# A change to a kernel

A Trainium2 kernel in raw Bass. Each change is traced through the code before it is run; then its result is given, and at the end why.

## The inputs

From the reference program:

~~~python
D_MODEL = 1024
BATCH = 1
SEQ = 256
DEPTH = 1
N_META = 16
EPS = 1e-6
MLA_HEADS = 8
Q_LORA = 384
KV_LORA = 256
QK_NOPE = 64
QK_ROPE = 32
V_DIM = 64
ROPE_BASE = 10000.0
Q_BLOCK = 128
LRU_WIDTH = D_MODEL
LRU_BLOCKS = 8
LRU_BW = LRU_WIDTH // LRU_BLOCKS
CONV_WIDTH = 4
LRU_C = 8.0
N_EXPERTS = 32
TOP_K = 4
D_FF = D_MODEL
SWIGLU_ALPHA = 1.702
SWIGLU_LIMIT = 7.0
EXPERT_BLOCK = 128
OFF_CQ = 0
OFF_CKV = OFF_CQ + Q_LORA
OFF_KR = OFF_CKV + KV_LORA
OFF_RX = OFF_KR + QK_ROPE
OFF_RG = OFF_RX + LRU_WIDTH
OFF_GATE = OFF_RG + LRU_WIDTH
D_IN = OFF_GATE + 2 * D_MODEL
kernel_name = 'hybrid_mla_rglru_moe_meta'
_drawn_inputs = setup_inputs
def setup_inputs(seed: int = 0) -> dict:
    key = jax.random.key(seed)
    ks = jax.random.split(key, 32)
    f32 = jnp.float32
    def nrm(k, shape, scale):
        return jax.random.normal(k, shape, f32) * scale
    def gain(k, shape):
        return 1.0 + 0.01 * jax.random.normal(k, shape, f32)
    L = DEPTH
    a0 = jax.random.uniform(ks[13], (L, LRU_WIDTH), f32, 0.9, 0.999)
    return {
        'x': nrm(ks[0], (BATCH, SEQ, D_MODEL), 1.0),
        'meta_tokens': nrm(ks[1], (N_META, D_MODEL), 1.0),
        'norm_mix_g': gain(ks[2], (L, D_MODEL)),
        'w_in': nrm(ks[3], (L, D_MODEL, D_IN), D_MODEL ** -0.5),
        'b_gate': nrm(ks[4], (L, 2 * D_MODEL), 0.02),
        'q_norm_g': gain(ks[5], (L, Q_LORA)),
        'w_uq': nrm(ks[6], (L, Q_LORA, MLA_HEADS * (QK_NOPE + QK_ROPE)), Q_LORA ** -0.5),
        'kv_norm_g': gain(ks[7], (L, KV_LORA)),
        'w_ukv': nrm(ks[8], (L, KV_LORA, MLA_HEADS * (QK_NOPE + V_DIM)), KV_LORA ** -0.5),
        'w_ao': nrm(ks[9], (L, MLA_HEADS * V_DIM, D_MODEL), (MLA_HEADS * V_DIM) ** -0.5),
        'conv_w': nrm(ks[10], (L, CONV_WIDTH, LRU_WIDTH), CONV_WIDTH ** -0.5),
        'conv_b': nrm(ks[11], (L, LRU_WIDTH), 0.02),
        'w_rg_a': nrm(ks[12], (L, LRU_BLOCKS, LRU_BW, LRU_BW), LRU_BW ** -0.5),
        'b_rg_a': nrm(ks[14], (L, LRU_WIDTH), 0.02),
        'w_rg_x': nrm(ks[15], (L, LRU_BLOCKS, LRU_BW, LRU_BW), LRU_BW ** -0.5),
        'b_rg_x': nrm(ks[16], (L, LRU_WIDTH), 0.02),
        'rg_lambda': jnp.log(a0) - jnp.log1p(-a0),
        'w_ro': nrm(ks[17], (L, LRU_WIDTH, D_MODEL), LRU_WIDTH ** -0.5),
        'w_out': nrm(ks[18], (L, D_MODEL, D_MODEL), D_MODEL ** -0.5),
        'norm_ffn_g': gain(ks[19], (L, D_MODEL)),
        'w_router': nrm(ks[20], (L, D_MODEL, N_EXPERTS), D_MODEL ** -0.5),
        'b_router': nrm(ks[21], (L, N_EXPERTS), 0.01),
        'w_up': nrm(ks[22], (L, N_EXPERTS, D_MODEL, 2 * D_FF), D_MODEL ** -0.5),
        'b_up': nrm(ks[23], (L, N_EXPERTS, 2 * D_FF), 0.02),
        'w_down': nrm(ks[24], (L, N_EXPERTS, D_FF, D_MODEL), D_FF ** -0.5),
        'b_down': nrm(ks[25], (L, N_EXPERTS, D_MODEL), 0.02),
        'norm_final_g': gain(ks[26], (D_MODEL,)),
    }
def setup_inputs(seed=0):
    import zlib
    import numpy as np
    out = dict(_drawn_inputs(seed))
    spreads = {}
    factors = {'b_gate': 3.245,
     'q_norm_g': 4.503,
     'kv_norm_g': 3.686,
     'b_rg_a': 33.802,
     'b_rg_x': 13.977,
     'b_up': 5.218,
     'b_down': 20.99,
     'norm_final_g': 176.431,
     'conv_b': 3.084,
     'norm_ffn_g': 3.097,
     'b_router': 4.33}
    for name, (base, spread) in spreads.items():
        noise = np.random.default_rng([zlib.crc32(name.encode()), seed]).standard_normal(out[name].shape)
        drawn = base * np.exp(spread * noise) if base else spread * noise
        out[name] = __import__('jax').numpy.asarray(drawn.astype(out[name].dtype))
    for name, factor in factors.items():
        out[name] = (out[name] * factor).astype(out[name].dtype)
    return out
~~~

## The kernel

This version passes the check below. Parts that the changes do not touch are left out, as marked.

~~~python
import math
from contextlib import ExitStack
import numpy as np
import concourse.bass as bass
from concourse import mybir
F32 = mybir.dt.float32
I32 = mybir.dt.int32
ALU = mybir.AluOpType
ACT = mybir.ActivationFunctionType
AX_X = mybir.AxisListType.X
P = 128
D = 1024
N_META = 16
SEQ = 256
T = SEQ + N_META
EPS = 1e-6
HEADS = 8
Q_LORA, KV_LORA = 384, 256
# ... lines 19 to 30 left out
OFF_RX = OFF_KR + ROPE
OFF_RG = OFF_RX + D
OFF_GATE = OFF_RG + D
KT = D // P
QT = Q_LORA // P
KVT = KV_LORA // P
TT = SEQ // P
# ... lines 38 to 43 left out
SLOTS = 16
SLOT = 2048
# ... lines 46 to 50 left out
SPAN = 2
# ... lines 52 to 62 left out
NVEC = _n
CA = {}
_n = 0
for _name, _w in (("ones", 128), ("ident", 128), ("mask", 272), ("rot", 32), ("cos", T), ("sin", T), ("head", 2), ("fold", 32)):
    CA[_name] = (_n, _n + _w)
    _n += _w
NCA = _n
# ... lines 70 to 100 left out
def mixer_loads():
    loads = [("in", 0, 256), ("in", 256, 256), ("in", 512, 160), ("in", OFF_RX, 256), ("in", OFF_RG, 256),
# ... lines 103 to 141 stand in the diff
            return ctx.enter_context(nc.sbuf_tensor(name, shape, dt))
        def sem(name):
            return ctx.enter_context(nc.semaphore(name))
        ring = sb("ring", [P, SLOTS, SLOT])
        ca = sb("ca", [P, NCA])
        vec = sb("vec", [P, NVEC])
        small = sb("small", [P, 160])
        WORK = 22944
        SPARE = 32
        work = sb("work", [P, WORK])
        ps = ctx.enter_context(nc.psum_tensor("ps", [P, 8, 512], F32))
        at = [0]
        def view(n, start=None):
            a = at[0] if start is None else start
            if start is None:
                at[0] += n
            assert a + n <= WORK, (a, n)
            return work[:, a:a + n]
        xnT = view(KT * T).rearrange("p (k t) -> p k t", k=KT)
# ... lines 161 to 178 left out
        gel_at = at[0]
        gel = view(KT * SEQ).rearrange("p (k t) -> p k t", k=KT)
# ... lines 181 to 183 left out
        S = view(2 * 2 * KEYS, gel_at + KT * SEQ + 128).rearrange("p (k c t) -> p k c t", k=2, c=2)
        ckvm = view(KVT * 4 * N_META, gel_at + KT * SEQ).rearrange("p (k v c j) -> p k v c j", k=KVT, v=2, c=2)
        xT = view(KT * T, rg_at).rearrange("p (k t) -> p k t", k=KT)
# ... lines 187 to 193 left out
        q_at = KT * T
# ... lines 195 to 199 left out
        mT = view(KT * SEQ, rg_at).rearrange("p (k t) -> p k t", k=KT)
        UNIT = SPAN * SLOT
        LATE = SPARE + 4 * UNIT
# ... lines 203 to 210 left out
        y = view(512, LATE + 3584)
        bup = view(512, LATE + 4096)
# ... lines 213 to 219 stand in the diff
        wr = view(KT * E, LATE + 5760).rearrange("p (k e) -> p k e", k=KT)
        rank = view(TT * E, LATE + 5760).rearrange("p (i e) -> p i e", i=TT)
# ... lines 222 to 226 left out
        lg = lgs[:, :, TOP_K:]
        brt = view(E, LATE + 6344)
# ... lines 229 to 246 stand in the diff
        topless = view(TT * (TOP_K + E), SPARE + 2 * UNIT + D).rearrange("p (i e) -> p i e", i=TT)
        late_ca = CA["mask"][0]
# ... lines 249 to 267 left out
        ident = ca[:, slice(*CA["ident"])]
# ... lines 269 to 289 left out
        hbg = col(16)
# ... lines 291 to 308 left out
        slot_loaded = [sem(f"slot_loaded{s}") for s in range(SLOTS)]
        unit_loaded = [sem(f"unit{r}_loaded") for r in range(2 * UNITS_E)]
        pair_loaded = [sem(f"pair{q}_loaded") for q in range(UNITS_E)]
        weights_used = sem("weights_used")
# ... lines 313 to 316 left out
        moe_in, bdn_in, gfin_in = (
            sem(n) for n in ("moe_in", "bdn_in", "gfin_in"))
        dve_chain = sem("dve_chain")
# ... lines 320 to 326 left out
        proj_done, proj_read, lora_sq, lora_sum, lora_var = (
            sem(n) for n in ("proj_done", "proj_read", "lora_sq", "lora_sum", "lora_var"))
# ... lines 329 to 332 left out
        probsT_done, probsT_ready, attn_done, attn_ready = (
            sem(n) for n in ("probsT_done", "probsT_ready", "attn_done", "attn_ready"))
        conv_ready, gelu_arg, gelu_tanh, gelu_free, lru_tanh = (
            sem(n) for n in ("conv_ready", "gelu_arg", "gelu_tanh", "gelu_free", "lru_tanh"))
        lru_arg, lru_sqrt, recurrence_done = (
            sem(n) for n in ("lru_arg", "lru_sqrt", "recurrence_done"))
        branch_done, branch_read, h_half, h_sumsq = (
# ... lines 340 to 345 stand in the diff
            sem(n) for n in ("wr_ready", "hT_done", "hT_ready", "hT_ready2", "logits_done"))
        mask_ready, gexp_done, pos_done, logT_done, logT_ready, gate_ready = (
            sem(n) for n in ("mask_ready", "gexp_done", "pos_done", "logT_done", "logT_ready", "gate_ready"))
        gateT_done, flag_ready, pick_ready, route_ready = (
            sem(n) for n in ("gateT_done", "flag_ready", "pick_ready", "route_ready"))
# ... lines 351 to 361 left out
        block = ctx.enter_context(nc.Block())
        jobs = []
        jobs += [("cq", i) for i in range(QT)] + [("ckv", i) for i in range(KVT)] + [("kr", 0)]
        jobs += [("rx", 0), ("rx", 1), ("rg", 0), ("rg", 1)]
        jobs += [("q", t) for t in range(6)] + [("k", g) for g in range(HEADS // 2)] + [("v", i) for i in range(3)]
        jobs += [("ra", 0), ("ra", 1), ("ri", 0), ("ri", 1)]
# ... lines 368 to 378 stand in the diff
        def _(spe):
            spe.dma_start(vec[:, :], vec_in[:, :]).then_inc(vec_in_s, 16)
            for c in range(4):
                q = SLOT // 4
                spe.dma_start(ring[:, 0, q * c:q * c + q], w_mix[0, :, q * c:q * c + q]).then_inc(head_in[c], 16)
            for n, (kind, a, w) in enumerate(LOADS):
# ... lines 385 to 390 stand in the diff
                used = load_width(kind, w)
                spe.dma_start(ring[:, s, 0:used], w_mix[n, :, 0:used]).then_inc(slot_loaded[s], 16)
                if n == 5:
                    for k in range(TT):
                        spe.dma_start(X[:, k, :], x_in[0, P * k:P * k + P, :]).then_inc(x_in_s, 16)
            def fetch(n, c):
                r = UNITS_E * (n % 2) + c
                spe.dma_start(RING[r], w_exp[n, c // 2, :, UNIT * (c % 2):UNIT * (c % 2) + UNIT]).then_inc(unit_loaded[r], 16)
            def fetch_half(n, c, h):
                r = UNITS_E * (n % 2) + c
# ... lines 401 to 417 stand in the diff
            for h in range(4):
                spe.wait_ge(weights_used, M0 - 4 + h + 1)
                fetch_half(1, 2 + h // SPAN, h % SPAN)
            fetch_half(1, 4, 1)
            spe.wait_ge(xn2_ready, TT + 1)
# ... lines 423 to 477 left out
        def _(pe):
            owed = [0]
            def settle(ins):
                if owed[0]:
                    ins.then_inc(weights_used, owed[0])
                    owed[0] = 0
            def slot_of(n):
# ... lines 485 to 491 stand in the diff
            for n, (kind, a, w) in enumerate(LOADS):
                load_at[(kind, a)] = n
            def begin(job):
                n = JOB[job]
                if n >= 3:
                    pe.wait_ge(proj_read, n - 2)
# ... lines 498 to 502 left out
            def project(job, c, width, lo, hi, part=0, last=False, rows=xnT):
                n, o, w = in_cols(c)
                wait_load(n)
                b = begin(job)
                wv = ring[:, slot_of(n), 0:KT * w].rearrange("p (k n) -> p k n", k=KT)
                for k in range(KT):
                    ins = nc.tensor.matmul(ps[part:part + width, b, 0:hi - lo], wv[:, k, o:o + width],
                                           rows[:, k, lo:hi], start=(k == 0), stop=(k == KT - 1))
                    if k == 0:
                        settle(ins)
                ins.then_inc(proj_done, 1)
                if last:
                    owed[0] += 1
# ... lines 516 to 529 left out
            wv = wslot(load_at[("in", 0)], KT)
# ... lines 531 to 556 left out
            wv = ring[:, slot_of(n), 0:KT * w].rearrange("p (k n) -> p k n", k=KT)
# ... lines 558 to 630 left out
            def attention_step(s):
                if s < NU:
                    if s == 0:
                        pe.wait_ge(rope_ready, 5)
                        pe.wait_ge(proj_read, JOB[("v", 2)] + 1)
                    if s >= 1:
                        pe.wait_ge(scores_read, s)
                    for c in range(2):
                        h = 2 * s + c
                        for b in range(TT):
                            ins = nc.tensor.matmul(ps[:, 4 + c, KEYS_AT[b]], qh[0:QD, h, P * b:P * b + P],
                                                   kh[0:QD, h, 0:N_META + P * (b + 1)], start=True, stop=True)
                    ins.then_inc(scores_done, 1)
                if s >= 2:
                    r = s - 2
                    pe.wait_ge(probsT_ready, r + 1)
                    if r >= 1:
                        pe.wait_ge(attn_ready, r)
                    o = ps[:, 3, 0:SEQ]
                    nc.tensor.matmul(o, vmeta[:, P * r:P * r + P], PTm.rearrange("p b q -> p (b q)"),
                                     start=True, stop=False, skip_group_check=True)
                    for t in range(TT):
                        for c in range(2):
                            h = 2 * r + c
                            ins = nc.tensor.matmul(o[VD * c:VD * c + VD, P * t:SEQ], vtok[:, t, VD * h:VD * h + VD],
                                                   PT[:, c, SEQ * t:SEQ + P * t], start=False, stop=(t == TT - 1),
                                                   skip_group_check=True)
                    ins.then_inc(attn_done, 1)
                if 1 <= s <= NU:
                    r = s - 1
                    pe.wait_ge(probs_ready, r + 1)
                    if r >= 1:
                        pe.wait_ge(probsT_ready, r)
                    for c in range(2):
                        for j, at in enumerate((N_META, KEYS0 + N_META, KEYS0 + N_META + P)):
                            nc.tensor.transpose(ps[:, 6 + c, P * j:P * j + P], S[:, r % 2, c, at:at + P], ident)
                    for b in range(TT):
                        ins = nc.tensor.transpose(ps[0:2 * N_META, 6 + b, 3 * P:4 * P],
                                                  Sm[:, r % 2, b, :, :].rearrange("p c j -> p (c j)"), ident)
                    ins.then_inc(probsT_done, 1)
            def lru_gates(p):
                n = load_at[("gates", 2 * p)]
                wait_load(n)
                wv = ring[:, slot_of(n), 0:4 * P].rearrange("p (g k n) -> p g k n", g=2, k=2)
# ... lines 675 to 695 left out
            def branch_begin():
                d = n_out[0]
                n_out[0] += 1
                if d == 0:
                    pe.wait_ge(attn_ready, NU)
# ... lines 701 to 735 stand in the diff
                        ins = nc.tensor.matmul(ps[:, b, 0:SEQ], wv[:, k, P * i:P * i + P], oT[:, k, :],
                                               start=(k == 0), stop=(k == 3))
                        if k == 0:
# ... lines 739 to 744 stand in the diff
                    ins = nc.tensor.transpose(ps[:, 4 + 2 * i + c, P * (k % 4):P * (k % 4) + P],
                                              X[:, i, P * k:P * k + P], ident)
# ... lines 747 to 754 left out
                ins.then_inc(logT_done, 1)
# ... lines 756 to 778 stand in the diff
            pe.wait_ge(msum_ready, 4)
            product(2, m21_22, w11, 0, 2)
            turn_h(0, 0)
            product(2, m21_22, w11, 2, 4).then_inc(weights_used, 1)
# ... lines 783 to 1029 left out
            wv = part(10, 3).rearrange("p (k n) -> p k n", k=2)
# ... lines 1031 to 1041 left out
            with pe.If(over > 0):
                with pe.Fori(0, BLOCKS - 1) as j:
                    with pe.Fori(0, E) as e:
# ... lines 1045 to 1057 left out
                        pe.wait_ge(gpickT_ready, n)
                        down(n, again)
# ... lines 1060 to 1065 stand in the diff
                act.dma_start(xT[:, 2 * c:2 * c + 2, :], xT_in[:, 2 * c:2 * c + 2, :]).then_inc(xT_in_s[c], 16)
            act.wait_ge(consts_set, 1)
            nc.scalar.activation(dummy[:, 0:1], dummy[:, 0:1], ACT.Exp)
            act.wait_ge(softplus_in, 1)
            nc.scalar.activation(sp[:, 0:8], sp[:, 0:8], ACT.Exp, scale=-1.0).then_inc(sp_exp, 1)
# ... lines 1071 to 1077 left out
            def read(job):
                n = JOB[job]
                kind, i = job
# ... lines 1081 to 1115 left out
                elif kind == "ra":
                    if i >= 2:
                        act.wait_ge(recurrence_done, i // 2)
# ... lines 1119 to 1136 stand in the diff
                    r = s - 2
                    act.wait_ge(attn_done, r + 1)
                    nc.scalar.activation(oT[:, r, :], ps[:, 3, 0:SEQ], ACT.Copy).then_inc(attn_ready, 1)
# ... lines 1140 to 1143 left out
            def attention_exp(s):
# ... lines 1145 to 1147 left out
                for b in range(TT):
                    for c in range(2):
                        j = 4 * (s % 2) + 2 * b + c
                        rows = S[:, s % 2, c, KEYS_AT[b]]
                        ins = nc.scalar.activation(rows, rows, ACT.Exp, bias=nmx[:, j:j + 1], accum_out=sm[:, j:j + 1])
# ... lines 1153 to 1175 stand in the diff
                nc.scalar.activation(ug, ug, ACT.Tanh, scale=GELU_C).then_inc(gelu_tanh, 1)
            def decay(p):
                if p == 0:
                    act.wait_ge(hc_ready, 1)
                act.wait_ge(proj_read, JOB[("ra", 2 * p + 1)] + 1)
                for k in range(2):
                    i = 2 * p + k
                    nc.scalar.activation(av[:, k, :], tr[:, k, :], ACT.Exp, bias=hc[:, i:i + 1], scale=hc[:, i:i + 1])
                    nc.scalar.activation(th[:, k, :], tr[:, k, :], ACT.Tanh, bias=nhc[:, i:i + 1],
                                         scale=nhc[:, i:i + 1])
                    ins = nc.scalar.activation(tr[:, k, :], tr[:, k, :], ACT.Exp, bias=hc2[:, i:i + 1],
                                               scale=hc2[:, i:i + 1])
                ins.then_inc(lru_tanh, 1)
            def input_scale(p):
                act.wait_ge(lru_arg, p + 1)
                nc.scalar.activation(th, th, ACT.Sqrt, scale=0.25).then_inc(lru_sqrt, 1)
            for job in jobs:
# ... lines 1193 to 1200 left out
                if job[0] == "ri" and job[1] % 2 == 1:
                    decay(job[1] // 2)
                    if job[1] > 1:
                        gelu(job[1] // 2)
# ... lines 1205 to 1212 stand in the diff
                                     ACT.Copy).then_inc(hT_ready, 1)
            def read_logT(i):
# ... lines 1215 to 1340 left out
        def _(dve):
            chain = [0]
            def link(ins):
                chain[0] += 1
                ins.then_inc(dve_chain, 1)
                dve.wait_ge(dve_chain, chain[0])
# ... lines 1347 to 1363 left out
            V.tensor_scalar(hbg, vec[:, VEC_AT["b_gate"]:VEC_AT["b_gate"] + 16], 0.5, None, ALU.mult)
# ... lines 1365 to 1505 left out
            def attention_step(s):
                if s < NU:
# ... lines 1508 to 1528 stand in the diff
                if kind == "rx":
                    if i % 2 == 0 and i > 2:
# ... lines 1531 to 1533 left out
                    conv(i)
                if job in step_after:
# ... lines 1536 to 1560 stand in the diff
                at_slot = slot_id.rearrange("p (i u t) -> p i u t", i=1, u=2).broadcast_to([P, TT, 2, CAP])
                wanted = posm[:, :, bass.ds(n, 2)].rearrange("p i (u t) -> p i u t", t=1).broadcast_to([P, TT, 2, CAP])
# ... lines 1563 to 1586 left out
                return V.scalar_tensor_tensor(out=xi, in0=ps[:, bank, :], scalar=scale, in1=xi, op0=ALU.mult, op1=ALU.add)
            def copy_hT(i, done):
# ... lines 1589 to 1595 stand in the diff
             .then_inc(sel0_ready, 1)
            V.memset(lgs[:, :, 0:TOP_K], -MASKED)
            dve.wait_ge(x_in_s, 16 * TT)
            dve.wait_ge(product_done, 1)
# ... lines 1600 to 1611 left out
            dve.wait_ge(weights_used, M0 - 2)
            add_half(0, 0, 1, 0.5).then_inc(h_half, 1)
            dve.wait_ge(h_sumsq, 1)
            V.tensor_scalar(ss2[:, 0:1], ss2[:, 0:1], 1.0 / D, EPS, ALU.mult, ALU.add).then_inc(h_var, 1)
            dve.wait_ge(h_std, 1)
            link(V.reciprocal(rs2[:, 0:1], rs2[:, 0:1]))
# ... lines 1618 to 1623 stand in the diff
            dve.wait_ge(weights_used, M0)
# ... lines 1625 to 1665 left out
            def activation(n, used):
                dve.wait_ge(weights_used, used)
                V.tensor_scalar(hg, ps[:, 0, :], LIMIT, None, ALU.min).then_inc(glu_ready, 1)
                V.tensor_scalar(hl, ps[:, 1, :], LIMIT, -LIMIT, ALU.min, ALU.max).then_inc(hidden_read, 1)
                dve.wait_ge(hidden_read, n + 1)
                V.scalar_tensor_tensor(out=hl, in0=hl, scalar=1.0, in1=hg, op0=ALU.add, op1=ALU.mult)\
                 .then_inc(lin_ready, 1)
                dve.wait_ge(lin_ready, n + 1)
                dve.wait_ge(sig_done, n + 1)
                V.tensor_tensor(hl, hl, sg, ALU.mult).then_inc(act_ready, 1)
# ... lines 1676 to 1730 left out
            V.reciprocal(rsf[:, 1:2], rsf[:, 1:2]).then_inc(f_rs, 1)
# ... lines 1732 to 1738 stand in the diff
    from concourse.bass_utils import run_bass_kernel_spmd as _run
# ... lines 1740 to 1761 left out
~~~

## The check

Each version is built for the chip and then run in the instruction-level simulator with its race detector on. The run must end, and the outputs must be finite and agree with the reference within bounds. A version can fail by a data race, a semaphore race, a deadlock, NaN or inf, wrong values, a read of memory that it has not written, or a refusal by the build. The simulator fills memory that was never written with NaN and refuses most reads of bytes that still belong to an earlier tile. The race detector takes semaphore waits and drains, with what follows from them, as order. Queue order serves between TensorE's matmuls and transposes, except in the row-tile case below; on another engine it does not order a compute instruction's write after an earlier compute instruction's read, whatever the distance. It also counts as data races, when nothing orders them, two engines on one PSUM bank and 32-partition quadrant, reads included; two matmuls from different row tiles of one tiling mode into one bank and quadrant; and two Pool instructions in which different Q7 cores both read or both write the same 16 partitions, the cores being counted from each operand's start partition. A wait on an engine's compute instruction covers its earlier compute instructions. Most reads of SBUF or PSUM bytes last written under another tensor's name are refused, padding included.

## Change 1, to the kernel above

~~~diff
--- before.py
+++ after.py
@@ -103,39 +103,47 @@
              ("uq", 0, 384), ("uq", 384, 384), ("ukv", 0, 1024), ("gates", 0, 2)]
     for p in range(1, 4):
         loads += [("in", OFF_RX + 256 * p, 256), ("in", OFF_RG + 256 * p, 256), ("gates", 2 * p, 2)]
-    loads += [("in", OFF_GATE + D + 256 * p, 256) for p in range(4)]
-    loads += [("ro", 256 * p, 256) for p in range(4)]
-    for h in range(2):
-        loads += [("in", OFF_GATE + 512 * h, 256), ("in", OFF_GATE + 512 * h + 256, 256), ("ao", 512 * h, 512)]
+    loads += [("in", OFF_GATE + 256 * p, 256) for p in range(4)]
+    loads += [("ao", 512 * h, 512) for h in range(2)]
+    for g, kind in enumerate(("gr", "ro")):
+        loads += [(kind, 0, 512), ("sum", 2 * g, 0), (kind, 1, 512), (kind, 2, 512), ("sum", 2 * g + 1, 0), (kind, 3, 512)]
     loads += [("out", n, 512) for n in range(4)]
     return loads
-OUT_BLOCKS = ((1, 1), (1, 0), (0, 0), (0, 1))
+TOKEN_BLOCKS = ((0, 0), (0, 1), (1, 1), (1, 0))
+BLOCKS_OF = {"gr": TOKEN_BLOCKS, "ro": TOKEN_BLOCKS, "out": ((1, 1), (1, 0), (0, 0), (0, 1))}
 LOADS = mixer_loads()
 M0 = len(LOADS)
-MIX_LANDINGS = [len(range(s, M0, SLOTS)) - (s == 0) for s in range(SLOTS)]
+LOAD_AT = {(kind, a): n for n, (kind, a, w) in enumerate(LOADS)}
+def landings(n):
+    return sum(1 for j in range(n % SLOTS, n + 1, SLOTS) if j and LOADS[j][0] != "sum")
+MIX_LANDINGS = [landings(M0 - SLOTS + (s - M0) % SLOTS) for s in range(SLOTS)]
 def load_width(kind, w):
-    return {"in": KT * w, "ro": KT * w, "uq": QT * w, "ukv": KVT * w, "ao": 4 * w, "out": 4 * w, "gates": 4 * P}[kind]
+    return {"in": KT * w, "gr": 4 * w, "ro": 4 * w, "sum": 0, "uq": QT * w, "ukv": KVT * w, "ao": 4 * w, "out": 4 * w, "gates": 4 * P}[kind]
 def pack_mixer(g):
     packed = np.zeros((M0, P, SLOT), np.float32)
     for n, (kind, a, w) in enumerate(LOADS):
+        if kind == "sum":
+            continue
         if kind == "gates":
             both = np.stack([g["w_rg_a"][0, a:a + w], g["w_rg_x"][0, a:a + w]], axis=0)
             flat = both.transpose(2, 0, 1, 3)
         else:
-            m = g[{"in": "w_in", "ro": "w_ro", "uq": "w_uq", "ukv": "w_ukv", "ao": "w_ao", "out": "w_out"}[kind]][0]
+            m = g[{"in": "w_in", "gr": "w_in", "ro": "w_ro", "uq": "w_uq", "ukv": "w_ukv", "ao": "w_ao", "out": "w_out"}[kind]][0]
             if kind == "uq":
                 heads = m.reshape(Q_LORA, 2, HEADS // 2, QD)
                 m = np.concatenate([heads[..., :NOPE].reshape(Q_LORA, 2, -1), heads[..., NOPE:].reshape(Q_LORA, 2, -1)], axis=2)
                 m = m.reshape(Q_LORA, HEADS * QD)
+            if kind == "gr":
+                m = m[:, OFF_GATE + D:OFF_GATE + 2 * D]
             m = m.reshape(-1, P, m.shape[1]).transpose(1, 0, 2)
-            if kind == "out":
-                r, c = OUT_BLOCKS[a]
+            if kind in BLOCKS_OF:
+                r, c = BLOCKS_OF[kind][a]
                 flat = m[:, 4 * r:4 * r + 4, 512 * c:512 * c + 512]
             else:
                 flat = m[:, :, a:a + w]
         packed[n, :, :load_width(kind, w)] = flat.reshape(P, -1)
     return packed
-def layer(nc, x_in, xT_in, vec_in, ca_in, cb_in, w_mix,
+def layer(nc, x_in, xT_in, vec_in, ca_in, cb_in, w_mix, b_gate,
           norm_ffn_g, w_router, b_router, w_exp, b_up, b_down, norm_final_g, out):
     with ExitStack() as ctx:
         def sb(name, shape, dt=F32):
@@ -213,7 +221,7 @@
         sel = view(2 * CAP, LATE + 4608).rearrange("p (b t) -> p b t", b=2)
         selm = view(TT * E, LATE + 4608 + CAP).rearrange("p (i e) -> p i e", i=TT)
         xeT = view(KT * P, LATE + 4736).rearrange("p (k t) -> p k t", k=KT)
-        ta = view(4 * SEQ, LATE + 4736).rearrange("p (k t) -> p k t", k=4)
+        bias = view(D, LATE + 4736)
         hT = view(KT * P, LATE + 4736).rearrange("p (k t) -> p k t", k=KT)
         actT2 = view(512, LATE + 4736).rearrange("p (j t) -> p j t", j=4)
         gpickT = view(TT * P, LATE + 5760).rearrange("p (i t) -> p i t", i=TT)
@@ -229,18 +237,32 @@
         block_base = view(NCOL, LATE + 6376)
         assert LATE + 6528 <= WORK
         counts = view(E, 0)
-        def out_block(n):
-            s = (M0 - 4 + n) % SLOTS
-            return ring[:, s, :].rearrange("p (k n) -> p k n", k=4)
-        w22, w21, w11, w12 = (out_block(n) for n in range(4))
-        w12_22 = view(SLOT, SPARE + UNIT).rearrange("p (k n) -> p k n", k=4)
-        w21_11 = view(SLOT, SPARE + UNIT + SLOT).rearrange("p (k n) -> p k n", k=4)
+        def weight_block(kind, a):
+            return ring[:, LOAD_AT[(kind, a)] % SLOTS, :].rearrange("p (k n) -> p k n", k=4)
+        w22, w21, w11, w12 = (weight_block("out", n) for n in range(4))
+        w12_22 = view(SLOT, SPARE + UNIT + SLOT).rearrange("p (k n) -> p k n", k=4)
+        w21_11 = view(SLOT, SPARE + 2 * UNIT).rearrange("p (k n) -> p k n", k=4)
         w11_22 = view(SLOT, SPARE + 3 * UNIT).rearrange("p (k n) -> p k n", k=4)
         m11, m12 = mT[:, 0:4, 0:P], mT[:, 4:8, 0:P]
         m21, m22 = mT[:, 0:4, P:SEQ], mT[:, 4:8, P:SEQ]
         m11_22 = view(512, LATE + 1024).rearrange("p (k t) -> p k t", k=4)
         m11_12 = view(512, LATE + 1536).rearrange("p (k t) -> p k t", k=4)
         m21_22 = ca[:, CA["mask"][0]:CA["mask"][0] + 512].rearrange("p (k t) -> p k t", k=4)
+        x11, x12 = xnT[:, 0:4, N_META:N_META + P], xnT[:, 4:8, N_META:N_META + P]
+        x21, x22 = xnT[:, 0:4, N_META + P:T], xnT[:, 4:8, N_META + P:T]
+        g11, g12 = gel[:, 0:4, 0:P], gel[:, 4:8, 0:P]
+        g21, g22 = gel[:, 0:4, P:SEQ], gel[:, 4:8, P:SEQ]
+        gtok = view(TT * D, q_at).rearrange("p (i d) -> p i d", i=TT)
+        asum = view(3 * 512, q_at + TT * D).rearrange("p (s k t) -> p s k t", s=3, k=4)
+        b_lo, b_step = bias[:, 0:512], bias[:, 512:1024]
+        t0, t1, t2 = (view(512, gel_at + KT * SEQ + 512 * j) for j in range(3))
+        t3 = ca[:, CA["mask"][0]:CA["mask"][0] + 512]
+        QUADS = ((0, 0), (1, 1), (0, 1), (1, 0))
+        TOKEN_BANKS = (0, 1, 2, 4)
+        TURN_BANKS = (3, 7)
+        def quad(j):
+            i, c = QUADS[j]
+            return gtok[:, i, 512 * c:512 * c + 512]
         y2 = hg
         gpickT2 = view(TT * P, LATE + 3072).rearrange("p (i t) -> p i t", i=TT)
         gffn = view(D, SPARE + 2 * UNIT)
@@ -340,6 +362,10 @@
             sem(n) for n in ("branch_done", "branch_read", "h_half", "h_sumsq"))
         wsum_ready, msum_ready, product_done = (
             sem(n) for n in ("wsum_ready", "msum_ready", "product_done"))
+        asum_ready, token_done, token_read, gate_summed, gate_tanh = (
+            sem(n) for n in ("asum_ready", "token_done", "token_read", "gate_summed", "gate_tanh"))
+        rec_ready, recT_done, recT_read, bias_in, gffn_in = (
+            sem(n) for n in ("rec_ready", "recT_done", "recT_read", "bias_in", "gffn_in"))
         h_var, h_std, xn2_ready = (
             sem(n) for n in ("h_var", "h_std", "xn2_ready"))
         wr_ready, hT_done, hT_ready, hT_ready2, logits_done = (
@@ -368,11 +394,11 @@
         for p in range(1, 4):
             for kinds in (("rx", "rg"), ("ra", "ri")):
                 jobs += [(kind, i) for kind in kinds for i in (2 * p, 2 * p + 1)]
-        jobs += [("gr", i) for i in range(8)] + [("ga", i) for i in range(8)]
+        jobs += [("ga", i) for i in range(8)]
         JOB = {job: n for n, job in enumerate(jobs)}
         NU = HEADS // 2
         step_after = {}
-        hosts = [("rx", 5), ("rx", 7), ("gr", 0), ("gr", 2), ("gr", 4), ("gr", 6)]
+        hosts = [("rx", 5), ("rx", 7), ("ga", 0), ("ga", 2), ("ga", 4), ("ga", 6)]
         for s in range(NU + 2):
             step_after[hosts[s]] = s
         @block.sync
@@ -385,6 +411,8 @@
                 s = n % SLOTS
                 if n == 0:
                     spe.wait_ge(head_in[1], 16)
+                    continue
+                if kind == "sum":
                     continue
                 if n >= SLOTS:
                     spe.wait_ge(weights_used, n - SLOTS + 1)
@@ -401,17 +429,13 @@
                 a = UNIT * (c % 2) + SLOT * h
                 spe.dma_start(RING[r][:, SLOT * h:SLOT * h + SLOT], w_exp[n, c // 2, :, a:a + SLOT]).then_inc(unit_loaded[r], 16)
             for c in range(6):
-                if c == 5:
-                    spe.wait_ge(proj_done, len(jobs))
-                    fetch(1, 0)
                 spe.wait_ge(weights_used, M0 - SLOTS + SPAN * (c + 1))
                 fetch(0, c)
-                if c == 2:
-                    spe.wait_ge(branch_done, KT)
-                    fetch_half(1, 5, 1)
+            fetch_half(1, 5, 1)
+            spe.wait_ge(recT_done, 4)
+            fetch(1, 0)
+            fetch_half(1, 1, 0)
             spe.wait_ge(product_done, 1)
-            fetch_half(1, 1, 0)
-            spe.wait_ge(product_done, 2)
             fetch_half(1, 1, 1)
             spe.wait_ge(product_done, 3)
             fetch_half(1, 5, 0)
@@ -485,7 +509,7 @@
                 return n % SLOTS
             def wait_load(n):
                 s = slot_of(n)
-                pe.wait_ge(slot_loaded[s], 16 * (n // SLOTS + (s > 0)))
+                pe.wait_ge(slot_loaded[s], 16 * landings(n))
             def wslot(n, k):
                 return ring[:, slot_of(n), :].rearrange("p (k n) -> p k n", k=k)
             load_at = {}
@@ -701,35 +725,20 @@
                 if d >= 2:
                     pe.wait_ge(branch_read, d - 1)
                 return (7, 3)[d % 2]
-            def recurrent_output(p):
-                n = load_at[("ro", 256 * p)]
-                wait_load(n)
-                wv = wslot(n, KT)
-                if p == 0:
-                    pe.wait_ge(recurrence_done, 4)
-                for i in range(2):
-                    b = branch_begin()
-                    for k in range(KT):
-                        ins = nc.tensor.matmul(ps[:, b, 0:SEQ], wv[:, k, P * i:P * i + P], gel[:, k, :],
-                                               start=(k == 0), stop=(k == KT - 1))
-                        if k == 0:
-                            settle(ins)
-                    ins.then_inc(branch_done, 1)
-                owed[0] += 1
-            for p in range(4):
-                for i in (2 * p, 2 * p + 1):
-                    project(("gr", i), OFF_GATE + D + P * i, P, N_META, T, last=(i % 2 == 1))
-                    if ("gr", i) in step_after:
-                        attention_step(step_after[("gr", i)])
-            for p in range(4):
-                recurrent_output(p)
+            def product(bank, m, w, lo=0, hi=4):
+                for k in range(lo, hi):
+                    ins = nc.tensor.matmul(ps[:, bank, :], m[:, k, :], w[:, k, :], start=(k == 0), stop=(k == 3))
+                    if k == 0:
+                        settle(ins)
+                return ins
+            for i in range(KT):
+                project(("ga", i), OFF_GATE + P * i, P, N_META, T, last=(i % 2 == 1))
+                if ("ga", i) in step_after:
+                    attention_step(step_after[("ga", i)])
             for g in range(2):
-                for i in range(4 * g, 4 * g + 4):
-                    project(("ga", i), OFF_GATE + P * i, P, N_META, T, last=(i % 2 == 1))
                 n = load_at[("ao", 512 * g)]
                 wait_load(n)
                 wv = wslot(n, 4)
-                pe.wait_ge(attn_ready, NU)
                 for i in range(4):
                     b = branch_begin()
                     for k in range(4):
@@ -739,6 +748,49 @@
                             settle(ins)
                     ins.then_inc(branch_done, 1)
                 owed[0] += 1
+            def token_product(q, m, w, frees=1):
+                if q >= 4:
+                    pe.wait_ge(token_read, q - 3)
+                product(TOKEN_BANKS[q % 4], m, w).then_inc(token_done, 1)
+                owed[0] += frees
+            def turn_rec(j):
+                i, c = QUADS[j]
+                pe.wait_ge(rec_ready, j + 1)
+                if j >= 2:
+                    pe.wait_ge(recT_read, j - 1)
+                for k in range(4):
+                    ins = nc.tensor.transpose(ps[:, TURN_BANKS[j % 2], P * k:P * k + P],
+                                              gtok[:, i, 512 * c + P * k:512 * c + P * k + P], ident)
+                ins.then_inc(recT_done, 1)
+            pe.wait_ge(proj_read, len(jobs))
+            for a in range(4):
+                wait_load(load_at[("gr", a)])
+            token_product(0, x11, weight_block("gr", 0))
+            token_product(1, x12, weight_block("gr", 3), frees=0)
+            pe.wait_ge(asum_ready, 1)
+            pe.wait_ge(wsum_ready, 3)
+            token_product(2, asum[:, 1], weight_block("sum", 1), frees=0)
+            token_product(3, x21, weight_block("sum", 0))
+            token_product(4, asum[:, 0], weight_block("gr", 1))
+            token_product(5, asum[:, 2], weight_block("gr", 2))
+            pe.wait_ge(wsum_ready, 7)
+            token_product(6, x22, weight_block("gr", 3), frees=2)
+            pe.wait_ge(recurrence_done, 4)
+            for a in range(4):
+                wait_load(load_at[("ro", a)])
+            token_product(7, g11, weight_block("ro", 0))
+            token_product(8, g12, weight_block("ro", 3), frees=0)
+            pe.wait_ge(asum_ready, 2)
+            token_product(9, asum[:, 1], weight_block("sum", 3), frees=0)
+            token_product(10, g21, weight_block("sum", 2))
+            pe.wait_ge(branch_read, KT)
+            turn_rec(0)
+            token_product(11, asum[:, 0], weight_block("ro", 1))
+            token_product(12, asum[:, 2], weight_block("ro", 2))
+            turn_rec(1)
+            pe.wait_ge(wsum_ready, 13)
+            token_product(13, g22, weight_block("ro", 3), frees=2)
+            turn_rec(2)
             def turn_h(i, c):
                 pe.wait_ge(h_half, ((2, 1), (3, 4))[i][c])
                 for k in range(4 * c, 4 * c + 4):
@@ -756,23 +808,19 @@
             def fold(i):
                 pe.wait_ge(logT_ready, i + 1)
                 nc.tensor.matmul(ps[:, (1, 3)[i], 0:E], logT, pick_e[:, 0:E], start=True, stop=True).then_inc(logits_done, 1)
-            pe.wait_ge(proj_read, len(jobs))
-            pe.wait_ge(wsum_ready, 5)
-            def product(bank, m, w, lo=0, hi=4):
-                for k in range(lo, hi):
-                    ins = nc.tensor.matmul(ps[:, bank, :], m[:, k, :], w[:, k, :], start=(k == 0), stop=(k == 3))
-                    if k == 0:
-                        settle(ins)
-                return ins
-            pe.wait_ge(branch_read, KT + 4)
+            pe.wait_ge(token_read, 12)
+            pe.wait_ge(recT_read, 1)
             product(4, m11, w12_22).then_inc(product_done, 1)
-            pe.wait_ge(branch_read, 2 * KT)
+            pe.wait_ge(recT_read, 2)
             product(5, m22, w21_11).then_inc(product_done, 1)
+            turn_rec(3)
             pe.wait_ge(msum_ready, 1)
             product(6, m11_22, w11_22).then_inc(product_done, 1)
             pe.wait_ge(msum_ready, 2)
+            pe.wait_ge(token_read, 13)
             product(0, m11_12, w22).then_inc(weights_used, 1)
             pe.wait_ge(msum_ready, 3)
+            pe.wait_ge(token_read, 14)
             product(1, m12, w21, 0, 2)
             turn_h(0, 1)
             product(1, m12, w21, 2, 4).then_inc(weights_used, 1)
@@ -1060,6 +1108,42 @@
                         pe.wait_ge(y_ready, n + 1)
                         scatter(0, y, gpickT)
                         scatter(1, y, gpickT).then_inc(more_done, 1)
+        @block.gpsimd
+        def _(pool):
+            done = [0]
+            def combine(out, a, b, op):
+                done[0] += 1
+                nc.gpsimd.tensor_tensor(out, a, b, op).then_inc(wsum_ready, 1)
+            def loaded(kind):
+                for a in range(4):
+                    n = LOAD_AT[(kind, a)]
+                    pool.wait_ge(slot_loaded[n % SLOTS], 16 * landings(n))
+            def three(kind, g):
+                loaded(kind)
+                pool.wait_ge(weights_used, LOAD_AT[("sum", 2 * g + 1)] - SLOTS + 1)
+                b11, b12, b22 = (weight_block(kind, a) for a in range(3))
+                third, second = weight_block("sum", 2 * g), weight_block("sum", 2 * g + 1)
+                combine(third, b22, b12, ALU.subtract)
+                combine(b12, b12, b11, ALU.subtract)
+                pool.wait_ge(wsum_ready, done[0])
+                combine(second, b22, b12, ALU.subtract)
+            def fourth(kind, g):
+                pool.wait_ge(token_done, 7 * g + 2)
+                b21 = weight_block(kind, 3)
+                combine(b21, weight_block("sum", 2 * g + 1), b21, ALU.subtract)
+            three("gr", 0)
+            three("ro", 1)
+            fourth("gr", 0)
+            loaded("out")
+            pool.wait_ge(attn_ready, NU)
+            pool.wait_ge(branch_done, KT)
+            pool.wait_ge(recurrence_done, 4)
+            combine(w12_22, w12, w22, ALU.subtract)
+            combine(w21_11, w21, w11, ALU.subtract)
+            combine(w11_22, w11, w22, ALU.add)
+            combine(w21, w21, w22, ALU.add)
+            combine(w12, w11, w12, ALU.add)
+            fourth("ro", 1)
         @block.scalar
         def _(act):
             for c in range(4):
@@ -1119,18 +1203,14 @@
                     ins = nc.scalar.activation(tr[:, i % 2, :], ps[:, b, 0:T], ACT.Tanh, bias=hba[:, i:i + 1], scale=0.5)
                 elif kind == "ri":
                     ins = nc.scalar.activation(ti[:, i % 2, :], ps[:, b, 0:T], ACT.Tanh, bias=hbx[:, i:i + 1], scale=0.5)
-                elif kind == "gr":
+                else:
                     if i == 0:
                         act.wait_ge(conv_ready, KT)
                     if i == 2:
                         act.wait_ge(lru_arg, 4)
                     if i == 4:
                         act.wait_ge(recurrence_done, 4)
-                    ins = nc.scalar.activation(mT[:, i, :], ps[:, b, 0:SEQ], ACT.Tanh, bias=hbg[:, 8 + i:9 + i], scale=0.5)
-                else:
-                    if i >= 4:
-                        act.wait_ge(branch_read, 4 + i + 1)
-                    ins = nc.scalar.activation(ta[:, i % 4, :], ps[:, b, 0:SEQ], ACT.Tanh, bias=hbg[:, i:i + 1], scale=0.5)
+                    ins = nc.scalar.activation(mT[:, i, :], ps[:, b, 0:SEQ], ACT.Tanh, bias=hbg[:, i:i + 1], scale=0.5)
                 ins.then_inc(proj_read, 1)
             def attention_read(s):
                 if s >= 2:
@@ -1153,23 +1233,21 @@
                 ins.then_inc(exp_done, 1)
             def moe_loads(job):
                 kind, i = job
-                if kind == "gr" and i < 4:
+                if kind == "ga" and i < 4:
                     c, b = i % 2, i // 2
                     act.dma_start(bup[E * i:E * i + E, :], b_up[0, :, F * b + 512 * c:F * b + 512 * c + 512]).then_inc(moe_in, 16)
-                if job == ("gr", 4):
+                if job == ("ga", 3):
+                    act.dma_start(bias, b_gate[0:1, D:2 * D].broadcast_to([P, D])).then_inc(bias_in, 16)
+                if job == ("ga", 4):
                     act.dma_start(wr, w_router[0].rearrange("(k p) e -> p k e", p=P)).then_inc(moe_in, 16)
-                if job == ("gr", 5):
+                if job == ("ga", 5):
                     act.dma_start(brt, b_router[0:1, :].broadcast_to([P, E])).then_inc(moe_in, 16)
-                if job == ("gr", 6):
+                if job == ("ga", 6):
                     act.dma_start(upper, cb_in[:, slice(*CB["upper"])]).then_inc(moe_in, 16)
-                if job == ("gr", 7):
+                if job == ("ga", 7):
                     act.dma_start(block_base, cb_in[:, slice(*CB["block_base"])]).then_inc(moe_in, 16)
-                if job == ("ga", 0):
                     act.wait_ge(attn_ready, NU)
-                    act.dma_start(gffn, norm_ffn_g[0:1, :].broadcast_to([P, D])).then_inc(moe_in, 16)
-                if job == ("ga", 1):
                     act.dma_start(slot_id, cb_in[:, slice(*CB["slot_id"])]).then_inc(moe_in, 16)
-                if job == ("ga", 2):
                     act.dma_start(pick_e, cb_in[:, slice(*CB["pick"])]).then_inc(moe_in, 16)
             def gelu(p):
                 act.wait_ge(gelu_arg, p + 1)
@@ -1205,8 +1283,13 @@
                 if job in step_after:
                     attention_read(step_after[job])
                     attention_exp(step_after[job])
-                if (job[0] == "rx" and job[1] % 2 == 0 and job[1] > 1) or job == ("gr", 0):
-                    input_scale(3 if job[0] == "gr" else job[1] // 2 - 1)
+                if (job[0] == "rx" and job[1] % 2 == 0 and job[1] > 1) or job == ("ga", 0):
+                    input_scale(3 if job[0] == "ga" else job[1] // 2 - 1)
+            for j in range(4):
+                act.wait_ge(gate_summed, j + 1)
+                nc.scalar.activation(quad(j), quad(j), ACT.Tanh, scale=0.5).then_inc(gate_tanh, 1)
+            act.wait_ge(product_done, 2)
+            act.dma_start(gffn, norm_ffn_g[0:1, :].broadcast_to([P, D])).then_inc(gffn_in, 16)
             def read_hT(i):
                 act.wait_ge(hT_done, 2 + i)
                 nc.scalar.activation(hT[:, 0:4, :], ps[:, 4 + 2 * i, :].rearrange("p (k t) -> p k t", k=4),
@@ -1508,21 +1591,77 @@
                     softmax_in(s)
                 if s < NU:
                     softmax_out(s)
-            def merge_rec(i):
-                dve.wait_ge(proj_read, JOB[("gr", i)] + 1)
+            def merge_attn(i):
+                dve.wait_ge(proj_read, JOB[("ga", i)] + 1)
                 dve.wait_ge(branch_done, i + 1)
                 V.scalar_tensor_tensor(out=mT[:, i, :], in0=mT[:, i, :], scalar=1.0, in1=ps[:, (7, 3)[i % 2], 0:SEQ],
                                        op0=ALU.add, op1=ALU.mult).then_inc(branch_read, 1)
-            def merge_attn(i):
-                dve.wait_ge(proj_read, JOB[("ga", i)] + 1)
-                dve.wait_ge(branch_done, KT + i + 1)
-                link(V.scalar_tensor_tensor(out=ta[:, i % 4, :], in0=ta[:, i % 4, :], scalar=1.0,
-                                            in1=ps[:, (7, 3)[i % 2], 0:SEQ], op0=ALU.add, op1=ALU.mult))
-                V.tensor_tensor(mT[:, i, :], mT[:, i, :], ta[:, i % 4, :], ALU.add).then_inc(branch_read, 1)
+            def row_sums(a11, a12, a21, a22):
+                link(V.tensor_tensor(asum[:, 0], a21, a22, ALU.add))
+                link(V.tensor_tensor(asum[:, 1], asum[:, 0], a11, ALU.subtract))
+                link(V.tensor_tensor(asum[:, 2], a12, asum[:, 1], ALU.subtract))
+                V.tensor_tensor(a21, a11, a21, ALU.subtract).then_inc(asum_ready, 1)
+            def token(q):
+                dve.wait_ge(token_done, q + 1)
+                return ps[:, TOKEN_BANKS[q % 4], :]
+            def gate_sums():
+                link(V.tensor_tensor(t0, token(0), b_lo, ALU.add))
+                dve.sem_inc(token_read, 1)
+                V.tensor_tensor(quad(0), token(1), t0, ALU.add).then_inc(gate_summed, 1)
+                link(V.tensor_tensor(t1, token(2), t0, ALU.add))
+                dve.wait_ge(gate_summed, 1)
+                dve.sem_inc(token_read, 2)
+                link(V.tensor_tensor(t2, t1, b_step, ALU.add))
+                link(V.tensor_tensor(t0, token(3), t1, ALU.add))
+                dve.sem_inc(token_read, 1)
+                link(V.tensor_tensor(t1, t0, b_step, ALU.add))
+                V.tensor_tensor(quad(1), token(4), t1, ALU.add).then_inc(gate_summed, 1)
+                link(V.tensor_tensor(t2, token(4), t2, ALU.add))
+                dve.wait_ge(gate_summed, 2)
+                dve.sem_inc(token_read, 1)
+                V.tensor_tensor(quad(2), token(5), t2, ALU.add).then_inc(gate_summed, 1)
+                V.tensor_tensor(quad(3), t0, token(6), ALU.subtract).then_inc(gate_summed, 1)
+                dve.wait_ge(gate_summed, 4)
+                dve.sem_inc(token_read, 2)
+            def gated(j):
+                dve.wait_ge(gate_tanh, j + 1)
+                V.scalar_tensor_tensor(out=quad(j), in0=quad(j), scalar=1.0, in1=t3, op0=ALU.add, op1=ALU.mult)\
+                 .then_inc(rec_ready, 1)
+            def add_rec(j):
+                i, c = QUADS[j]
+                dve.wait_ge(recT_done, j + 1)
+                mq = mT[:, 4 * c:4 * c + 4, P * i:P * i + P]
+                V.tensor_tensor(mq, ps[:, TURN_BANKS[j % 2], :].rearrange("p (k t) -> p k t", k=4), mq, ALU.add)\
+                 .then_inc(recT_read, 1)
+            def rec_sums():
+                link(V.tensor_copy(t0, token(7)))
+                dve.sem_inc(token_read, 1)
+                link(V.tensor_tensor(t3, token(8), t0, ALU.add))
+                dve.sem_inc(token_read, 1)
+                gated(0)
+                link(V.tensor_tensor(t1, token(9), t0, ALU.add))
+                dve.sem_inc(token_read, 1)
+                link(V.tensor_tensor(t0, token(10), t1, ALU.add))
+                dve.sem_inc(token_read, 1)
+                add_rec(0)
+                link(V.tensor_tensor(t3, token(11), t0, ALU.add))
+                gated(1)
+                link(V.tensor_tensor(t2, token(11), t1, ALU.add))
+                dve.sem_inc(token_read, 1)
+                dve.wait_ge(rec_ready, 2)
+                link(V.tensor_tensor(t3, token(12), t2, ALU.add))
+                dve.sem_inc(token_read, 1)
+                gated(2)
+                add_rec(1)
+                dve.wait_ge(rec_ready, 3)
+                link(V.tensor_tensor(t3, t0, token(13), ALU.subtract))
+                dve.sem_inc(token_read, 1)
+                gated(3)
+                add_rec(2)
             gelu_end(0)
-            for job in jobs[JOB[("ra", 0)]:JOB[("ga", 0)]]:
+            for job in jobs[JOB[("ra", 0)]:]:
                 kind, i = job
-                if job == ("gr", 0):
+                if job == ("ga", 0):
                     gelu_end(3)
                 if kind == "ri" and i % 2 == 1:
                     recur_arg(i // 2)
@@ -1536,25 +1675,24 @@
                     attention_step(step_after[job])
                 if kind == "rg" and i % 2 == 1:
                     gelu_arg_of(i // 2)
-                if job == ("gr", 1):
+                if job == ("ga", 1):
                     recur(3)
             for i in range(KT):
-                merge_rec(i)
-            for n in range(4):
-                s = (M0 - 4 + n) % SLOTS
-                dve.wait_ge(slot_loaded[s], 16 * MIX_LANDINGS[s])
+                merge_attn(i)
             dve.wait_ge(attn_ready, NU)
-            V.tensor_tensor(w12_22, w12, w22, ALU.subtract).then_inc(wsum_ready, 1)
-            V.tensor_tensor(w21_11, w21, w11, ALU.subtract).then_inc(wsum_ready, 1)
-            V.tensor_tensor(w11_22, w11, w22, ALU.add).then_inc(wsum_ready, 1)
-            V.tensor_tensor(w21, w21, w22, ALU.add).then_inc(wsum_ready, 1)
-            V.tensor_tensor(w12, w11, w12, ALU.add).then_inc(wsum_ready, 1)
-            for i in range(KT):
-                merge_attn(i)
-            dve.wait_ge(branch_read, 2 * KT)
+            row_sums(x11, x12, x21, x22)
+            dve.wait_ge(bias_in, 16)
+            link(V.tensor_tensor(b_step, b_step, b_lo, ALU.subtract))
+            gate_sums()
+            row_sums(g11, g12, g21, g22)
+            rec_sums()
+            dve.wait_ge(recT_read, 2)
             V.tensor_tensor(m11_22, m11, m22, ALU.add).then_inc(msum_ready, 1)
+            dve.wait_ge(recT_read, 3)
             V.tensor_tensor(m11_12, m11, m12, ALU.add).then_inc(msum_ready, 1)
             V.tensor_tensor(m12, m12, m22, ALU.subtract).then_inc(msum_ready, 1)
+            add_rec(3)
+            dve.wait_ge(recT_read, 4)
             V.tensor_tensor(m21_22, m21, m22, ALU.add).then_inc(msum_ready, 1)
             V.tensor_tensor(m21, m21, m11, ALU.subtract).then_inc(msum_ready, 1)
             def pick_tokens(n):
@@ -1589,7 +1727,7 @@
                 dve.wait_ge(hT_done, done)
                 V.tensor_copy(hT[:, 4:8, :], ps[:, 5 + 2 * i, :].rearrange("p (k t) -> p k t", k=4))\
                  .then_inc(hT_ready2, 1)
-            dve.wait_ge(moe_in, 16 * 11)
+            dve.wait_ge(moe_in, 16 * 10)
             g8 = vec[:, VEC_AT["norm_ffn_g"]:VEC_AT["norm_ffn_g"] + KT].rearrange("p (k a) -> p k a", a=1)
             V.tensor_tensor(wr, wr, g8.broadcast_to([P, KT, E]), ALU.mult).then_inc(wr_ready, 1)
             V.tensor_scalar(sel[:, 0, :], ones[:, 0:CAP], pick_e[:, 0:1], None, ALU.mult)\
@@ -1618,6 +1756,7 @@
             dve.wait_ge(weights_used, M0 - 1)
             add_half(1, 0, 2, 0.5).then_inc(h_half, 1)
             link(add_half(1, 1, 2, -0.5))
+            dve.wait_ge(gffn_in, 16)
             normed(0, 0, D)
             dve.wait_ge(h_sumsq, 2)
             V.tensor_scalar(ssb, ss2[:, 1:2], 1.0 / D, EPS, ALU.mult, ALU.add).then_inc(h_var, 1)
@@ -1732,7 +1871,7 @@
             dve.wait_ge(f_rs, 2)
             V.scalar_tensor_tensor(out=fin[:, 1, 0:512], in0=ps[:, 6, :], scalar=rsf[:, 1:2],
                                    in1=gfin[:, 0:512], op0=ALU.mult, op1=ALU.mult).then_inc(fin_dve, 1)
-_INS = ["x", "xT", "vec", "ca", "cb", "w_mix",
+_INS = ["x", "xT", "vec", "ca", "cb", "w_mix", "b_gate",
         "norm_ffn_g", "w_router", "b_router", "w_exp", "b_up", "b_down", "norm_final_g"]
 def kernel(**inputs):
     import concourse.bacc as _bacc
~~~

### Trace

1. The hunks in order.
 - Loads: `gr` and `ro` become four 512-wide blocks each plus two empty `sum` slots. `ga` comes first. New `landings`, `MIX_LANDINGS`, `b_gate` input.
 - Views: `bias` replaces `ta`; `w12_22` and `w21_11` move; new `gtok`, `asum`, `t0`-`t3`, banks 0, 1, 2, 4 and 3, 7.
 - Ten new semaphores; jobs lose `gr`.
 - Sync: the fetches wait on `recT_done` and `product_done`.
 - TensorE: `token_product`, `turn_rec`, new waits before `product`.
 - Pool: a new block makes the weight sums.
 - ScalarE: four gate tanh, a `bias` load, a later `gffn` load.
 - VectorE: `row_sums`, `gate_sums`, `rec_sums`, `add_rec`; `moe_in` 11 to 10, plus `gffn_in`.

2. Load numbers. There are 9 opening loads, 9 in the loop, gates 18-21 and `ao` 22-23. Then `gr` 0, sum0, 1, 2, sum1, 3 are 24-29, `ro` likewise 30-35, `out` 36-39. So M0=40. Slots are 8-13, then 14, 15, 0, 1, 2, 3, then 4-7. `landings(25)` counts load 9 only; `landings(32)` counts 16 and 32, since `if j` drops load 0. Sync issues exactly those DMAs, because `if kind == "sum": continue` skips the sums. The counts agree.

3. Could Pool write a sum slot still in use? `three("gr", 0)` waits `weights_used` 28-16+1=13, covering loads 9 and 12. `three("ro", 1)` waits 19, covering loads 15 and 18. Both slots are free.

4. `weights_used` afterwards. It is 24 at q0's first matmul. q0 owes 1 (25, posted by q1), q3 1 (26), q4 27, q5 28, q6 two (30), q7 31, q10 32, q11 33, q12 34, q13 two (36, posted by the first `product(4, ...)` matmul). `fetch(0, 0)` waits 26, when gr0 and sum0 have been read; `fetch(0, 2)` waits 30; `fetch(0, 5)` waits 36. Loads 36-39 wait 21-24, with no dependence on the token products. The four later explicit increments reach 40=M0.

5. Pool values and counts. The `wsum_ready` order is T3, T1, T2 for gr (1-3), the same for ro (4-6), gr T4 (7), out sums (8-12), ro T4 (13). Is T1 complete before `combine(second, b22, b12, ...)`? Yes: `pool.wait_ge(wsum_ready, done[0])` with 2, then 5. Is ro's T2 (6) complete when `fourth("ro", 1)` reads it? No direct wait follows it, but `token_done` 9 follows PE's `wsum_ready` 7, which covers 6.

6. Pool's `combine(b12, b12, b11, ...)` follows a read of `b12` with no wait. Does that race? The check says queue order does not order a write after an earlier read. The passing kernel, however, holds the same shape on VectorE: `w21` read for `w21_11`, then `V.tensor_tensor(w21, w21, w22, ALU.add)`, and `m21_22` followed by `m21 = m21 - m11`. In each the writer reads the overwritten range itself, as here and in `w21`, `w12` and `b21`. Every Pool operand starts at partition 0, so each Q7 core stays in its own 16 partitions, as the Trainium skill gives the split; no cross-core access arises. The point remains a moderate risk on Pool.

7. Arithmetic. Blocks 0..3 are B11, B12, B22, B21. `asum` is S1=A21+A22, S2=S1-A11, S4=A12-S2; A21 becomes S3=A11-A21. Products q0-q6 are A11B11, A12B21, S2T2, S3T3, S1T1, S4B22, A22T4. `quad(0)`=P1+P2; `quad(1)`=P1+P6+P7+P5; `quad(2)`=P1+P6+P5+P3; `quad(3)`=P1+P6+P7-P4. That is Winograd's scheme. The bias: `t0` holds `b_lo`, and `b_step` (hi minus lo) is added once on each column-1 path. Tanh at scale 0.5 matches the earlier `hbg` halving. `rec_sums` repeats the combination without bias.

8. Bank reuse. q waits `token_read` q-3. VectorE posts 1, 3, 4, 5, 7, then 8 to 14. q5 needs 2 (met by 3 after q2), q8 needs 5 (after q4), q9 needs 6 (met by 7 after q6), q13 needs 10. No cycle. Posts follow a `link` or `gate_summed` wait, so the reads are complete; the `link` after `quad(1)` covers that earlier read. `product(4)` waits 12 for q11 in bank 4, bank 0 waits 13, bank 1 waits 14. Banks 3 and 7 are free by `branch_read` KT, and `turn_rec(2)` and `(3)` wait `recT_read` 1 and 2.

9. Deadlock among `rec_ready`, `recT_done`, `recT_read`? turn_rec(0) needs gated(0), which needs q8. add_rec(0) precedes token 11, and PE issues turn_rec(0) before q11. turn_rec(1) needs q11, already issued. q13 then waits `wsum_ready` 13, which Pool gives after `token_done` 9. turn_rec(3) needs rec_ready 4, posted before add_rec(2), and `recT_read` 2. It closes.

10. Temporaries. `t0` is rewritten by token 3 after `gate_summed` 1; `t3` after a `link`, after `rec_ready` 2 and after `rec_ready` 3. `asum` is rewritten after `token(6)`, so PE has read it. `a21` of xnT is overwritten after all projections: `merge_attn(7)` waits `proj_read` and `branch_done`. `m21_22` over `t3` follows `recT_read` 4, which follows `rec_ready` 4.

11. Memory overlaps. `gtok` is 2176-4224, `asum` 4224-5760; `fetch(1, 0)` and the first half of unit 1 wait `recT_done` 4, the last reader. `w12_22` is 6176-8224 and `w21_11` 8224-10272; `gffn` lies in the latter and waits `product_done` 2. The RING, `rg_at` and `slot_id` lines and the views before `gel_at` are left out, so whether `gel`, `t0`-`t2` or the early `bias` DMA (job `ga` 3) meet other live bytes cannot be formed. One sign favours the layout: the old half fetch of unit 5 waited for the readers of `gel`, and the new wait at 36 covers those readers too.

12. Operand rules. The Trainium skill bars Pool from PSUM; its operands are all SBUF. VectorE takes one PSUM input at most in every new op. `moe_in` is now 4+1+1+1+1+1+1=10, which matches. `bias_in` and `gffn_in` are waited before use.

13. Weighing: no certain fault was found. The riskiest new access is Pool's in-place `combine(b12, ...)` after the read of `b12`, closed by the same in-place form in the passing code; next are the overlaps on left-out lines. A data race there would be the likeliest failure. The forecast is a pass.

Verdict before the run: it passes the check (chance of passing: 70 in 100).

### Result

The version passed the check. It also gave the right result on a Trainium2 chip.

## Why change 1 passed

A near version failed with a data race:

~~~text
RaceCondition: Single-core race (core 0)
WRITE(ca) without proper synchronization with prior op READ(ca) which is DVE instruction #247, but this WRITE is only synchronized with DVE instructions through #246.
Prior Instruction I-3954 : DVE TensorScalarPtr wait:S[gate_tanh]>=3 out=[dt.float32@work_set+2688:[[22944, 128], [1, 512]]] in=[dt.float32@work_set+2688:[[22944, 128], [1, 512]], 1, dt.float32@ca_set+256:[[1138, 128], [1, 512]]] op0=AluOpType.add reverse0=False op1=AluOpType.mult reverse1=False apply_transpose=False is_tensor_scalar_addr=False is_scalar_tensor_tensor=True is_tensor_tensor_scan=False negate_second_output=False  update:S[rec_ready]++1
[cut]
~~~

From that version to this one:

~~~diff
--- before.py
+++ after.py
@@ -1649,8 +1649,10 @@
                 link(V.tensor_tensor(t2, token(11), t1, ALU.add))
                 dve.sem_inc(token_read, 1)
+                dve.wait_ge(rec_ready, 2)
                 link(V.tensor_tensor(t3, token(12), t2, ALU.add))
                 dve.sem_inc(token_read, 1)
                 gated(2)
                 add_rec(1)
+                dve.wait_ge(rec_ready, 3)
                 link(V.tensor_tensor(t3, t0, token(13), ALU.subtract))
                 dve.sem_inc(token_read, 1)
~~~

The easiest place to break is `t3`, one buffer that `rec_sums` writes four times and each `gated(j)` reads as `in1`. A rewrite must come after the previous `gated` read has finished. The check states that queue order on an engine other than TensorE does not order a write after an earlier read.

The last rewrite is `link(V.tensor_tensor(t3, t0, token(13), ALU.subtract))`. In the near version only `add_rec(1)` stands between it and `gated(2)`, and its `recT_done` 2 follows `rec_ready` 2, not 3. `token(13)` does not help either: `turn_rec(2)`, the PE's wait for `rec_ready` 3, is issued after product 13. So `dve.wait_ge(rec_ready, 3)` is the line that orders it.

The near version lacked both added waits. Its message names the read: `wait:S[gate_tanh]>=3` is `gated(2)`, and `ca_set+256` is the start of `mask`, hence `t3`. The writer is cut off in the message; the rewrite from `token(13)` is the likely one, synchronized only through #246, one short of #247.

The added `dve.wait_ge(rec_ready, 2)` appears redundant by the check's rule: the `link` on `t2` follows `gated(1)` and covers it. Removing it alone is not run.

The trace in hindsight. The forecast was right. Step 10 decided it, with "after `rec_ready` 2 and after `rec_ready` 3", but in one phrase. Step 13 ranked the Pool overwrite of `b12` as riskiest, while the near version failed on `t3`.

Step 4 is false in "with no dependence on the token products". Load 39 waits 24, and the 24th increment is the debt of the second `ao` load, posted by the first matmul of product 0. No cycle follows, since product 0 needs only loads up to 29.

Step 4's fourth explicit increment is on left-out lines; three are printed. Step 6 closed on the passing code, and step 11 left its overlaps open. The pass settles that the checker accepts both; the chip result was also right.

To carry over. When one scratch buffer is rewritten on VectorE after an unlinked read, as `t3` is after each `gated(j)`, look for a wait between them that covers that very read. A wait reached through another engine counts only if that engine's own waits, with what follows from them, cover the read.
